# A change to a kernel

A Trainium2 kernel in Tile. Each change is traced through the code before it is run; then its result is given, and at the end why.

## The inputs

From the reference program:

~~~python
D_MODEL = 1024
BATCH = 1
SEQ = 512
DEPTH = 2
ATT_HEAD_DIM = 64
ATT_WIDTH = D_MODEL // 2
ATT_HEADS = ATT_WIDTH // ATT_HEAD_DIM
Q_BLOCK = 128
LRU_WIDTH = D_MODEL
LRU_BLOCK_DIM = 64
LRU_BLOCKS = LRU_WIDTH // LRU_BLOCK_DIM
LRU_CONV = 4
LRU_C = 8.0
RWKV_HEAD_DIM = 64
RWKV_WIDTH = D_MODEL // 2
RWKV_HEADS = RWKV_WIDTH // RWKV_HEAD_DIM
DECAY_LORA = 64
AAA_LORA = 64
GATE_LORA = 128
RWKV_GN_EPS = 64e-5
D_FF = ((8 * D_MODEL // 3 + 127) // 128) * 128
N_BRANCH = 3
N_SUB = 3
N_ADA = 3 * N_SUB
LN_EPS = 1e-5
DEEPNORM_ALPHA = (2 * DEPTH) ** 0.25
DEEPNORM_BETA = (8 * DEPTH) ** -0.25
ATT_COLS = 3 * ATT_WIDTH + ATT_HEADS
LRU_COLS = 2 * LRU_WIDTH
RWKV_COLS = 3 * RWKV_WIDTH + DECAY_LORA + AAA_LORA + GATE_LORA
GATE_COLS = N_BRANCH * D_MODEL
D_IN = ATT_COLS + LRU_COLS + RWKV_COLS + GATE_COLS
kernel_name = "hybrid_fox_rglru_rwkv7_macaron_deepnorm"
~~~

The reference program's inputs, by name, type and shape:

~~~text
x: float32 [1, 512, 1024]
c: float32 [1, 1024]
ada_w: float32 [2, 1024, 9216]
ada_b: float32 [2, 9216]
ln_g: float32 [2, 3, 1024]
ln_b: float32 [2, 3, 1024]
ffn_up: float32 [2, 2, 1024, 5632]
ffn_down: float32 [2, 2, 2816, 1024]
w_in: float32 [2, 1024, 8456]
fox_f_bias: float32 [2, 8]
lru_conv_w: float32 [2, 4, 1024]
lru_conv_b: float32 [2, 1024]
lru_ga_w: float32 [2, 16, 64, 64]
lru_ga_b: float32 [2, 1024]
lru_gx_w: float32 [2, 16, 64, 64]
lru_gx_b: float32 [2, 1024]
lru_lambda: float32 [2, 1024]
rwkv_mu: float32 [2, 1792]
rwkv_w0: float32 [2, 512]
rwkv_w2: float32 [2, 64, 512]
rwkv_a0: float32 [2, 512]
rwkv_a2: float32 [2, 64, 512]
rwkv_g2: float32 [2, 128, 512]
rwkv_k_k: float32 [2, 512]
rwkv_k_a: float32 [2, 512]
rwkv_r_k: float32 [2, 8, 64]
rwkv_gn_w: float32 [2, 512]
rwkv_gn_b: float32 [2, 512]
w_proj_a: float32 [2, 512, 1024]
w_proj_b: float32 [2, 1024, 1024]
w_proj_c: float32 [2, 512, 1024]
w_out: float32 [2, 1024, 1024]
~~~

## The kernel

This version passes the check below. Parts that the changes do not touch are left out, as marked.

~~~python
import math
from contextlib import ExitStack
import concourse.bass as bass
import concourse.tile as tile
from concourse import mybir
from concourse._compat import with_exitstack
from concourse.masks import make_identity
F32 = mybir.dt.float32
F32R = mybir.dt.float32r
AF = mybir.ActivationFunctionType
ALU = mybir.AluOpType
PSUM = bass.MemoryType.PSUM
P = 128
S = 512
D = 1024
DFF = 2816
NT = S // P
KB = D // P
ALPHA = 4 ** 0.25
LN_EPS = 1e-5
U8 = mybir.dt.uint8
I32 = mybir.dt.int32
H = 8
DH = 64
NC = S // 64
WBASE = {"raw": 3, "hi": 4}
WEXT = {"raw": 0, "hi": 5}
BANKS = {"g": 2, "s": 3, "r": 2, "c": 1}
WIDE = {"g": "ggrr", "s": "sssc"}
CHUNKS = (4, 4, 4, 5, 5)
GELU = math.sqrt(2 / math.pi)
EXPC = math.exp(-0.5)
GN_EPS = 64e-5
LRU_C = 8.0
GATED = 8
GBUF = 2
O_ATT, O_LRU, O_RWKV, O_GATE = 0, 1544, 3592, 5384
VECS = [("lru_conv_w", 32), ("lru_conv_b", 8), ("lru_ga_b", 8), ("lru_gx_b", 8), ("lru_lambda", 8),
        ("rwkv_mu", 14), ("rwkv_w0", 4), ("rwkv_a0", 4), ("rwkv_k_k", 4), ("rwkv_k_a", 4), ("rwkv_r_k", 4),
        ("rwkv_gn_w", 4), ("rwkv_gn_b", 4)]
HALVES = (("lru_ga_b", 8), ("lru_gx_b", 8), ("rwkv_w0", 4), ("rwkv_a0", 4))
class Trunk:
    def __init__(self, ctx, tc, a, out):
        self.tc, self.nc, self.a, self.out = tc, tc.nc, a, out
        self.bg = []
        self.n = 0
        self.on_pool = False
        self.wmode, self.wcount = "all", {"raw": -1, "hi": -1}
        self.cp = ctx.enter_context(tc.tile_pool(name="const", bufs=1))
        self.wp = ctx.enter_context(tc.tile_pool(name="weights", bufs=1))
        self.sp = ctx.enter_context(tc.tile_pool(name="small", bufs=3))
        self.pp = ctx.enter_context(tc.tile_pool(name="psum", bufs=1, space=PSUM))
        self.wide, self.turn = True, {"g": -1, "s": -1}
        self.dp = ctx.enter_context(tc.tile_pool(name="spill", bufs=1, space=bass.MemoryType.DRAM))
        self.xs = self.dp.tile([S, D], F32, name="xspill")
        self.gd = self.dp.tile([max(GATED, 1), P, S], F32, name="gspill")
        nc, cp = self.nc, self.cp
        self.hhi = cp.tile([P, KB, S], F32R, name="hhi")
        self.hlo = cp.tile([P, KB, S], F32R, name="hlo")
        self.ident = cp.tile([P, P], F32, name="ident")
        make_identity(nc, self.ident)
        self.ones = cp.tile([P, P], F32, name="ones")
        nc.vector.memset(self.ones, 1.0)
        self.mhalf = cp.tile([P, 8], F32, name="mhalf")
        nc.vector.memset(self.mhalf, -0.5)
    def masks(self):
        nc, cp = self.nc, self.cp
        with self.tc.tile_pool(name="mk", bufs=1) as mp:
            s = mp.tile([P, 64], I32, name="mk_s")
            t = mp.tile([P, 64], I32, name="mk_t")
            x = mp.tile([P, 64], I32, name="mk_x")
            e = mp.tile([P, 64], I32, name="mk_e")
            f = mp.tile([P, 64], I32, name="mk_f")
            nc.gpsimd.iota(s, pattern=[[0, 64]], base=0, channel_multiplier=1)
            nc.gpsimd.iota(t, pattern=[[1, 64]], base=0, channel_multiplier=0)
            nc.vector.tensor_scalar(out=s, in0=s, scalar1=63, scalar2=None, op0=ALU.bitwise_and)
            nc.vector.tensor_tensor(out=x, in0=s, in1=t, op=ALU.bitwise_xor)
            self.mq = cp.tile([P, 6, 64], U8, name="mq")
            self.mt = cp.tile([P, 6, 64], U8, name="mt")
            for l in range(6):
                nc.vector.tensor_scalar(out=e, in0=x, scalar1=l, scalar2=None, op0=ALU.arith_shift_right)
                nc.vector.tensor_scalar(out=e, in0=e, scalar1=1, scalar2=None, op0=ALU.is_equal)
                for pos, m in ((t, self.mq), (s, self.mt)):
                    nc.vector.tensor_scalar(out=f, in0=pos, scalar1=l, scalar2=1, op0=ALU.arith_shift_right,
                                            op1=ALU.bitwise_and)
                    nc.vector.tensor_tensor(out=f, in0=f, in1=e, op=ALU.bitwise_and)
                    nc.vector.tensor_copy(m[:, l, :], f)
            nc.vector.tensor_tensor(out=e, in0=t, in1=s, op=ALU.is_gt)
            nc.vector.tensor_tensor(out=f, in0=t, in1=s, op=ALU.is_ge)
            self.amask = cp.tile([P, 2, P], F32, name="amask")
            for par in range(2):
                r0, a0 = (0, 64) if par == 0 else (64, 0)
                nc.vector.tensor_copy(self.amask[:, par, r0 : r0 + 64], f)
                nc.vector.tensor_copy(self.amask[:, par, a0 : a0 + 64], e)
        self.id64 = cp.tile([P, 64], F32, name="id64")
        nc.vector.tensor_copy(self.id64[0:64], self.ident[0:64, 0:64])
        nc.vector.tensor_copy(self.id64[64:P], self.ident[64:P, 64:P])
        self.hones = cp.tile([P, P], F32, name="hones")
        nc.vector.memset(self.hones, 0.0)
        nc.vector.memset(self.hones[0:64, 0:64], 1.0)
        nc.vector.memset(self.hones[64:P, 64:P], 1.0)
        self.causal = cp.tile([P, P], F32, name="causal")
        nc.vector.memset(self.causal, 0.0)
        nc.gpsimd.affine_select(out=self.causal, in_=self.causal, pattern=[[-1, P]], compare_op=ALU.is_ge,
                                fill=-1e30, base=0, channel_multiplier=1)
    def nm(self, s):
        self.n += 1
        return f"{s}_{self.n}"
    def ps(self, tag):
        if self.wide:
            self.turn[tag] = i = (self.turn[tag] + 1) % 4
            tag = WIDE[tag][i]
        return self.pp.tile([P, 512], F32, tag=tag, bufs=BANKS[tag], name=self.nm("p" + tag))
    def open_res(self):
        self.res = ExitStack()
        self.lp = self.res.enter_context(self.tc.tile_pool(name=self.nm("res"), bufs=1, reuse_waits="tile"))
        self.xt = self.lp.tile([P, NT, D], F32, name=self.nm("xt"))
        self.gb = self.lp.tile([P, D], F32, name=self.nm("gb"))
        self.lng = self.lp.tile([P, D], F32, name=self.nm("lng"))
        self.lnb = self.lp.tile([P, D], F32, name=self.nm("lnb"))
    def slot(self, kind):
        nb, ne = WBASE[kind], WEXT[kind]
        if self.wmode == "base" or not ne:
            return self.wp, nb
        if self.wmode == "ext":
            return self.we, ne
        i = self.wcount[kind] = (self.wcount[kind] + 1) % (nb + ne)
        return (self.wp, nb) if i < nb else (self.we, ne)
    def open_we(self):
        self.wes = ExitStack()
        self.we = self.wes.enter_context(self.tc.tile_pool(name=self.nm("we"), bufs=1, reuse_waits="tile"))
        self.ap = self.we
    def raw(self, *aps):
        pool, n = self.slot("raw")
        t = pool.tile([P, 2048], F32, tag="raw", bufs=n, name=self.nm("raw"))
        views, o = [], 0
        for ap in aps:
            k, c = ap.shape[1], ap.shape[2]
            v = t[:, o : o + k * c].rearrange("p (k c) -> p k c", k=k)
            self.nc.sync.dma_start(out=v, in_=ap)
            views.append(v)
            o += k * c
        return views
    def split_w(self, v, pool=None, bufs=None):
        k, c = v.shape[1], v.shape[2]
        if pool is None:
            pool, bufs = self.slot("hi")
        hi = pool.tile([P, k, c], F32R, tag="hi", bufs=bufs, name=self.nm("hi"))
        lo = pool.tile([P, k, c], F32R, tag="lo", bufs=bufs, name=self.nm("lo"))
        self.nc.scalar.activation(hi, v, AF.Copy)
        eng = self.nc.gpsimd if self.on_pool else self.nc.vector
        eng.tensor_tensor(out=lo, in0=v, in1=hi.bitcast(F32), op=ALU.subtract)
        return hi, lo
    def mm3(self, ps, lhi, llo, rhi, rlo, start, stop):
        mm = self.nc.tensor.matmul
        mm(out=ps, lhsT=lhi, rhs=rhi, start=start, stop=False)
        mm(out=ps, lhsT=lhi, rhs=rlo, start=False, stop=False)
        mm(out=ps, lhsT=llo, rhs=rhi, start=False, stop=stop)
    def bg_step(self, n=1):
        for _ in range(n):
            while self.bg:
                try:
                    next(self.bg[0])
                    break
                except StopIteration:
                    self.bg.pop(0)
            if not self.bg:
                return
    def bg_drain(self):
        while self.bg:
            self.bg_step()
    def load_c(self):
        nc = self.nc
        c8 = self.lp.tile([P, D], F32, tag="tmp", bufs=1, name="c8")[0:KB, 0:P]
        nc.sync.dma_start(out=c8, in_=self.a["c"].rearrange("o (k p) -> (o k) p", p=P))
        ps = self.ps("s")
        nc.tensor.transpose(ps[:, 0:KB], c8, self.ident[0:KB, 0:KB])
        self.cact = self.cp.tile([P, KB], F32, name="cact")
        nc.scalar.activation(self.cact, ps[:, 0:KB], AF.Silu)
    def ada_start(self, l, v, acc):
        self.nc.gpsimd.memset(acc, 0.0)
        self.nc.sync.dma_start(out=acc[0:1, :], in_=self.a["ada_b"][l : l + 1, v * D : (v + 1) * D])
        return acc
    def ada(self, l, v, dst, add, mul, acc=None):
        nc = self.nc
        w = self.a["ada_w"][l, :, v * D : (v + 1) * D].rearrange("(k p) f -> p k f", p=P)
        acc = self.ada_start(l, v, self.ap.tile([P, D], F32, tag="acc", bufs=1, name=self.nm("acc"))) if acc is None else acc
        for kk in range(KB // 2):
            (r,) = self.raw(w[:, 2 * kk : 2 * kk + 2, :])
            for i in range(2):
                k = 2 * kk + i
                nc.vector.scalar_tensor_tensor(out=acc, in0=r[:, i, :], scalar=self.cact[:, k : k + 1], in1=acc,
                                               op0=ALU.mult, op1=ALU.add)
            yield
        ps = self.ps("s")
# ... lines 196 to 200 left out
    def spread(self, g):
        for h in range(2):
            ps = self.ps("s")
            for i in range(4):
                k = 4 * h + i
                self.nc.tensor.matmul(out=ps[:, i * P : (i + 1) * P], lhsT=g[:, k : k + 1].to_broadcast([P, P]),
                                      rhs=self.ident, start=True, stop=True)
            self.nc.vector.tensor_copy(self.gb[:, h * 512 : (h + 1) * 512], ps)
    def col(self, name):
        return self.cp.tile([P, KB], F32, tag=name, bufs=2, name=self.nm(name))
    def rstd(self, ssum, n, eps):
        w = ssum.shape[1]
        v = self.sp.tile([P, w], F32, tag=f"var{w}", bufs=3 if w == 1 else 2, name=self.nm("var"))
        self.nc.vector.tensor_scalar(out=v, in0=ssum, scalar1=1.0 / n, scalar2=eps, op0=ALU.mult, op1=ALU.add)
        r = self.sp.tile([P, w], F32, tag=f"rstd{w}", bufs=3 if w == 1 else 2, name=self.nm("rstd"))
        self.nc.gpsimd.tensor_tensor(out=r, in0=v, in1=self.mhalf[:, 0:w], op=ALU.pow)
        return r
    def stats(self, x, s):
        nc = self.nc
        nm = self.sp.tile([P, 1], F32, tag="nm", name=self.nm("nm"))
        nc.vector.tensor_scalar(out=nm, in0=s, scalar1=-1.0 / D, scalar2=None, op0=ALU.mult)
        junk = self.lp.tile([P, D], F32, tag="xn", bufs=2, name=self.nm("junk"))
        ss = self.sp.tile([P, 1], F32, tag="ss", name=self.nm("ss"))
        nc.scalar.activation(junk, x, AF.Square, bias=nm, accum_out=ss)
        return nm, self.rstd(ss, D, LN_EPS)
    def modulate(self, t, s, sub):
        self.affine(t, self.turned(self.normed(t, s), "s"), *self.mods[sub])
    def normed(self, t, s):
        nc = self.nc
        x = self.xt[:, t, :]
        nm, r = self.stats(x, s)
        nr = self.sp.tile([P, 1], F32, tag="nr", name=self.nm("nr"))
        nc.vector.tensor_tensor(out=nr, in0=nm, in1=r, op=ALU.mult)
        xn = self.lp.tile([P, D], F32, tag="xn", bufs=2, name=self.nm("xn"))
        nc.scalar.activation(xn, x, AF.Identity, bias=nr, scale=r)
        return xn
    def turned(self, xn, tag):
        pss = [self.ps(tag), self.ps(tag)]
        for k in range(KB):
            self.nc.tensor.transpose(pss[k // 4][:, k % 4 * P : (k % 4 + 1) * P], xn[:, k * P : (k + 1) * P], self.ident)
        return pss
    def affine(self, t, pss, sc1, sh, g):
        nc = self.nc
        hf = self.lp.tile([P, KB, P], F32, tag="hf", bufs=1, name=self.nm("hf"))
# ... lines 245 to 255 left out
    def load_ln(self, l, s):
        nc = self.nc
        nc.sync.dma_start(out=self.lng, in_=self.a["ln_g"][l, s : s + 1, :].broadcast_to([P, D]))
        nc.sync.dma_start(out=self.lnb, in_=self.a["ln_b"][l, s : s + 1, :].broadcast_to([P, D]))
    def finish(self, t, pss, nxt, add_alpha):
        nc = self.nc
        x = self.xt[:, t, :]
        tmp = self.lp.tile([P, D], F32, tag="tmp", bufs=1, name=self.nm("tmp"))
        s2 = self.sp.tile([P, 2], F32, tag="s2", name=self.nm("s2"))
# ... lines 265 to 269 left out
        s = self.sp.tile([P, 1], F32, tag="s", name=self.nm("s"))
# ... lines 271 to 273 left out
        s = self.sp.tile([P, 1], F32, tag="s", name=self.nm("s"))
# ... lines 275 to 282 left out
    def token_major(self, acc, lhs, rhs, first, last, kbs, by_tile, then=None):
        todo = [(t, k) for t in range(NT) for k in kbs] if by_tile else [(t, k) for k in kbs for t in range(NT)]
        for t, k in todo:
            tk = slice(t * P, (t + 1) * P)
            (ahi, alo), (whi, wlo) = lhs(k), rhs(k)
            for h in range(2):
                c = slice(h * 512, (h + 1) * 512)
                self.mm3(acc[t][h], ahi[:, tk], alo[:, tk], whi[:, 0, c], wlo[:, 0, c], k == first, k == last)
            if by_tile and k == last and t:
                then(t - 1)
        if by_tile:
            then(NT - 1)
    def accumulators(self, early):
        tags = [early] * 2 + ["g" if early == "s" else "s"] * 2
        return [[self.ps(tag), self.ps(tag)] for tag in tags]
    def ffn(self, l, f, sub, nxt, begin):
        nc = self.nc
        up = self.a["ffn_up"][l, f].rearrange("(k p) f -> p k f", p=P)
        down = self.a["ffn_down"][l, f].rearrange("(k p) f -> p k f", p=P)
        with self.tc.tile_pool(name=self.nm("ffn"), bufs=1, reuse_waits="tile") as fp:
            def up_load(b, n):
                u, g = (up[:, :, o + b * P : o + (b + n) * P] for o in (0, DFF))
                if n == 2:
                    (u,), (g,) = self.raw(u), self.raw(g)
                else:
                    u, g = self.raw(u, g)
                return [[r[:, :, i * P : (i + 1) * P] for r in (u, g)] for i in range(n)]
            def up_mm(pss, ws, a, b):
                for ps, w in zip(pss, ws):
                    self.gemm_part(ps, w, a, b)
            def up_act(pss, hi, lo):
                su = fp.tile([P, S], F32, tag="su", bufs=2, name=self.nm("su"))
                nc.scalar.activation(su, pss[0], AF.Silu)
                nc.vector.tensor_tensor(out=su, in0=pss[1], in1=su, op=ALU.mult)
                self.split_act(su, hi, lo)
            b0 = 0
            for c, n in enumerate(CHUNKS):
# ... lines 320 to 323 left out
                ahi = fp.tile([P, n, S], F32R, tag="ahi", name=self.nm("ahi"))
                alo = fp.tile([P, n, S], F32R, tag="alo", name=self.nm("alo"))
# ... lines 326 to 358 left out
                for j in range(0, n, 2):
                    m = min(2, n - j)
                    (r,) = self.raw(down[:, b0 + j : b0 + j + m, :])
                    for i in range(m):
                        if last and j + i == WEXT["hi"]:
# ... lines 364 to 367 left out
                def evict(t):
                    x = self.xt[:, t, :]
                    tmp = self.lp.tile([P, D], F32, tag="tmp", bufs=1, name=self.nm("tmp"))
                    for h in range(2):
                        cc = slice(h * 512, (h + 1) * 512)
                        nc.vector.tensor_tensor(out=tmp[:, cc], in0=acc[t][h], in1=self.gb[:, cc], op=ALU.mult)
                        nc.vector.scalar_tensor_tensor(out=x[:, cc], in0=x[:, cc], scalar=ALPHA if c == 0 else 1.0,
                                                       in1=tmp[:, cc], op0=ALU.mult, op1=ALU.add)
# ... lines 376 to 380 left out
    def load_vecs(self, l):
        nc, cp = self.nc, self.cp
        rows = sum(n for _, n in VECS)
        vcol = cp.tile([P, rows], F32, tag="vcol", bufs=2, name=self.nm("vcol"))
        self.voff = {}
        t = self.lp.tile([P, D], F32, tag="tmp", bufs=1, name=self.nm("vrow"))[0:rows, 0:P]
# ... lines 387 to 401 left out
        omu = cp.tile([P, 14], F32, tag="omu", bufs=2, name=self.nm("omu"))
        oka = cp.tile([P, 4], F32, tag="oka", bufs=2, name=self.nm("oka"))
# ... lines 404 to 406 left out
        half = cp.tile([P, 24], F32, tag="vhalf", bufs=2, name=self.nm("vhalf"))
# ... lines 408 to 414 left out
    def vec(self, name, i, n=1):
        o = self.voff[name] + i
        return self.vcol[:, o : o + n]
    def tanh_half(self, out, src, name, i):
        o = sum(n for k, n in HALVES[: [k for k, _ in HALVES].index(name)]) + i
        self.nc.scalar.activation(out, src, AF.Tanh, bias=self.vhalf[:, o : o + 1], scale=0.5)
    def softplus_neg(self, y, pool, tag):
        nc = self.nc
        shape = list(y.shape)
        T = lambda n: pool.tile(shape, F32, tag=tag + n, name=self.nm(tag + n))
# ... lines 425 to 437 left out
        nc.vector.tensor_tensor(out=p, in0=p, in1=e, op=ALU.add)
        return p
    def gemm_fm(self, w, ps):
        self.gemm_part(ps, self.split_w(w), 0, S)
    def gemm_part(self, ps, ws, a, b):
        hi, lo = ws
        for k in range(KB):
            self.mm3(ps[:, a:b], hi[:, k, :], lo[:, k, :], self.hhi[:, k, a:b], self.hlo[:, k, a:b], k == 0, k == KB - 1)
    def shift(self, ps, i, dst):
        nc = self.nc
        nc.scalar.activation(dst, ps, AF.Copy, scale=self.omu[:, i : i + 1])
        nc.vector.scalar_tensor_tensor(out=dst[:, 1:S], in0=ps[:, 0 : S - 1], scalar=self.vec("rwkv_mu", i),
                                       in1=dst[:, 1:S], op0=ALU.mult, op1=ALU.add)
    def split_act(self, src, hi, lo):
        self.nc.scalar.activation(hi, src, AF.Copy)
        self.nc.vector.tensor_tensor(out=lo, in0=src, in1=hi.bitcast(F32), op=ALU.subtract)
    def rwkv_pair(self, l, p, rp):
        nc = self.nc
        V = lambda name: self.vec("rwkv_" + name, p)
        Z = lambda n: rp.tile([P, S], F32, tag="z", bufs=7, name=self.nm(n))
        T1 = lambda n, shape: rp.tile(shape, F32, tag=n, bufs=1, name=self.nm(n))
# ... lines 459 to 461 left out
        w2a2, g2 = T1("w2a2", [P, P]), T1("g2", [P, P])
# ... lines 463 to 472 left out
        L = Z("L")
# ... lines 474 to 481 left out
        Pp = T1("Pp", [P, NC, 65])
# ... lines 483 to 493 left out
        rn = self.sp.tile([P, 8], F32, tag="rn", bufs=2, name=self.nm("rn"))
# ... lines 495 to 504 left out
        AR = T1("AR", [P, NT, 4, 64])
# ... lines 506 to 515 left out
        pc = self.sp.tile([P, NC], F32, tag="pc", bufs=2, name=self.nm("pc"))
# ... lines 517 to 532 left out
        UV = T1("UV", [P, NC, P])
# ... lines 534 to 540 left out
        KT = T1("KT", [P, NC, P])
# ... lines 542 to 552 left out
        AM = T1("AM", [P, 2, NC, P])
# ... lines 554 to 568 left out
        Q = T1("Q", [P, 8, 64])
        T, Y = (Z(n).rearrange("p (u c) -> p u c", u=8) for n in "TY")
        for m in (Q, T):
            nc.gpsimd.tensor_copy(m, self.id64.unsqueeze(1).to_broadcast([P, 8, 64]))
        HV = ((slice(0, 64), 1, 0), (slice(64, P), 0, 64))
        def xt(half, u):
            r, par, c0 = HV[half]
            return AM[r, u // 4, 2 * (u % 4) + par, c0 : c0 + 64]
        def rounds(lhs, rhs, w=64, o=0):
            ps = [self.ps("r"), self.ps("r")]
            rows = [slice(64 * half + o, 64 * half + o + w) for half in range(2)]
            for u in range(8):
                for half in range(2):
                    mm(out=ps[half][rows[half], u * w : (u + 1) * w], lhsT=lhs(half, u), rhs=rhs(half, u), start=True, stop=True)
            return [ps[half][rows[half], 0 : 8 * w].rearrange("p (u c) -> p u c", u=8) for half in range(2)]
        def pred(dst, mask, src):
            for half in range(2):
                r = HV[half][0]
                nc.vector.copy_predicated(dst[r], mask[r].unsqueeze(1).to_broadcast([64, 8, 64]), src[half])
        of = lambda m: (lambda half, u: m[HV[half][0], u, :])
# ... lines 589 to 619 left out
        S0, SP, UX = T1("S0", [P, P]), T1("SP", [P, P]), T1("UX", [P, P])
# ... lines 621 to 634 left out
            nc.vector.tensor_copy(UX[ru], px[ru])
            if c < NC - 1:
                ts(out=SP, in0=S0, scalar1=pc[:, c : c + 1], scalar2=None, op0=ALU.mult)
            for hh in range(2):
                mm(out=pu[ru, hh * 64 : hh * 64 + 64], lhsT=Q[ru, 4 * hh + t, :], rhs=UX[ru, hh * 64 : hh * 64 + 64],
                   start=True, stop=True)
            act(UV[ru, c, :], pu[ru], AF.Copy)
            for hh in range(2):
                mm(out=px[rv, hh * 64 : hh * 64 + 64], lhsT=AM[:, hh, c, cr : cr + 64],
                   rhs=UV[:, c, hh * 64 : hh * 64 + 64], start=False, stop=True, skip_group_check=True)
            if c < NC - 1:
                for hh in range(2):
                    r = slice(64 * hh, 64 * hh + 64)
                    mm(out=pst[r], lhsT=KT[:, c, hh * 64 : hh * 64 + 64], rhs=UV[:, c, hh * 64 : hh * 64 + 64],
                       start=True, stop=True)
                for hh in range(2):
                    r = slice(64 * hh, 64 * hh + 64)
                    stt(out=S0[r, r], in0=pst[r], scalar=pc[r, c : c + 1], in1=SP[r, r], op0=ALU.mult, op1=ALU.add)
            nc.vector.tensor_copy(Yt[rv, t, :], px[rv])
            yield
        y3 = Yt.rearrange("p t (h v) -> p (t h) v", h=2)
        sm = self.sp.tile([P, 8], F32, tag="gsum", bufs=2, name=self.nm("gsum"))
        nc.vector.tensor_reduce(out=sm, in_=y3, op=ALU.add, axis=mybir.AxisListType.X)
        ts(out=sm, in0=sm, scalar1=-1.0 / DH, scalar2=None, op0=ALU.mult)
        bc = lambda v: v.unsqueeze(2).to_broadcast([P, 8, DH])
        tt(out=y3, in0=y3, in1=bc(sm), op=ALU.add)
        yq = Z("yq")
        act(yq, Yt.rearrange("p t c -> p (t c)"), AF.Square)
        sv = self.sp.tile([P, 8], F32, tag="gvar", bufs=2, name=self.nm("gvar"))
        nc.vector.tensor_reduce(out=sv, in_=yq.rearrange("p (g v) -> p g v", v=DH), op=ALU.add, axis=mybir.AxisListType.X)
        rg = self.rstd(sv, DH, GN_EPS)
        tt(out=y3, in0=y3, in1=bc(rg), op=ALU.mult)
        yield
        py = self.ps("r")
        for t in range(NT):
            nc.tensor.transpose(py[:, t * P : (t + 1) * P], Yt[:, t, :], self.ident)
        o = Z("o")
        act(o, py, AF.Identity, bias=V("gn_b"), scale=V("gn_w"))
        tt(out=o, in0=o, in1=bv, op=ALU.add)
        pg = self.ps("r")
        mm(out=pg, lhsT=g2, rhs=self.sgl, start=True, stop=True)
        tt(out=self.rout[:, p, :], in0=o, in1=pg, op=ALU.mult)
        yield
    def fox_prelude(self, l, ap):
        nc = self.nc
        (w,) = self.raw(self.w_in[:, :, 1536:1544])
        hi, lo = self.split_w(w)
        fb = ap.tile([P, H], F32, tag="fbias", name=self.nm("fbias"))
        nc.scalar.dma_start(out=fb, in_=self.a["fox_f_bias"][l : l + 1, :].broadcast_to([P, H]))
        ps = self.ps("s")
        for k in range(KB):
            self.mm3(ps[0:H, :], hi[:, k, :], lo[:, k, :], self.hhi[:, k, :], self.hlo[:, k, :], k == 0, k == KB - 1)
        yf = ap.tile([P, S], F32, tag="e", bufs=2, name=self.nm("yf"))[0:H, :]
        nc.vector.tensor_copy(yf, ps[0:H, :])
        ps = self.ps("s")
        for t in range(NT):
            nc.tensor.transpose(ps[:, t * H : (t + 1) * H], yf[:, t * P : (t + 1) * P], self.ident[0:H, 0:H])
        y = ap.tile([P, NT, H], F32, tag="fy", name=self.nm("fy"))
        nc.vector.tensor_tensor(out=y, in0=ps[:, 0 : NT * H].rearrange("p (t h) -> p t h", t=NT),
                                in1=fb.unsqueeze(1).to_broadcast([P, NT, H]), op=ALU.add)
        sp = self.softplus_neg(y, ap, "fsp")
        ps = self.ps("s")
        for t in range(NT):
            nc.tensor.transpose(ps[0:H, t * P : (t + 1) * P], sp[:, t, :], self.ident)
        nF = ap.tile([P, S], F32, tag="e", bufs=2, name=self.nm("nF"))[0:H, :]
        ones = self.ones[0:H, 0:1].to_broadcast([H, S])
        nc.vector.tensor_tensor_scan(out=nF, data0=ones, data1=ps[0:H, :], initial=0.0, op0=ALU.mult, op1=ALU.add)
        nc.vector.tensor_scalar(out=nF, in0=nF, scalar1=8.0, scalar2=None, op0=ALU.mult)
        self.nF = self.dp.tile([H, S], F32, tag="nF", bufs=2, name=self.nm("nFd"))
        nc.sync.dma_start(out=self.nF, in_=nF)
    def fox_pair(self, l, p, ap):
        nc = self.nc
        mm = nc.tensor.matmul
        qs = ap.tile([P, S], F32, tag="q", bufs=1, name=self.nm("q"))
        ks = ap.tile([P, S], F32, tag="k", bufs=1, name=self.nm("k"))
        vs = ap.tile([P, NT, P], F32, tag="v", bufs=1, name=self.nm("v"))
        nc.scalar.activation(qs, self.gemm("aq", p), AF.Copy)
        yield 5.2
        nc.vector.tensor_copy(ks, self.gemm("ak", p))
        yield 5.2
        vf = ap.tile([P, S], F32, tag="e", bufs=2, name=self.nm("vf"))
        nc.vector.tensor_copy(vf, self.gemm("av", p))
        pv = self.ps("s")
        for t in range(NT):
            nc.tensor.transpose(pv[:, t * P : (t + 1) * P], vf[:, t * P : (t + 1) * P], self.ident)
        nc.scalar.activation(vs.rearrange("p t c -> p (t c)"), pv, AF.Copy)
        yield 5.2
        ot = ap.tile([P, NT, P], F32, tag="ot", bufs=1, name=self.nm("ot"))
        for hh in range(2):
            h = 2 * p + hh
            r = slice(64 * hh, 64 * hh + 64)
            fb = ap.tile([P, S], F32, tag="fb", bufs=2, name=self.nm("fb"))
            nc.sync.dma_start(out=fb, in_=self.nF[h : h + 1, :].broadcast_to([P, S]))
            yield 0.9
            for i in range(NT):
                n = i * P
                fm = ap.tile([P, P], F32, tag="fm", bufs=2, name=self.nm("fm"))
                nc.gpsimd.tensor_tensor(out=fm, in0=fb[:, n : n + P], in1=self.causal, op=ALU.add)
                sc = self.ps("s")
                mm(out=sc[:, 0 : n + P], lhsT=qs[r, n : n + P], rhs=ks[r, 0 : n + P], start=True, stop=True)
                e = ap.tile([P, S], F32, tag="e", bufs=2, name=self.nm("e"))
                m = self.sp.tile([P, 2], F32, tag="mx", name=self.nm("mx"))
                nc.vector.tensor_tensor_reduce(out=e[:, n : n + P], in0=sc[:, n : n + P], in1=fm, scale=0.125,
                                               scalar=-3e38, op0=ALU.add, op1=ALU.max, accum_out=m[:, 0:1])
                last = m[:, 0:1]
                if i:
                    nc.vector.tensor_tensor_reduce(out=e[:, 0:n], in0=sc[:, 0:n], in1=fb[:, 0:n], scale=0.125,
                                                   scalar=last, op0=ALU.add, op1=ALU.max, accum_out=m[:, 1:2])
                    last = m[:, 1:2]
                nm = self.sp.tile([P, 1], F32, tag="nmx", name=self.nm("nmx"))
                nc.vector.tensor_scalar(out=nm, in0=last, scalar1=-1.0, scalar2=None, op0=ALU.mult)
                rs = self.sp.tile([P, 1], F32, tag="rsum", name=self.nm("rsum"))
                nc.scalar.activation(e[:, 0 : n + P], e[:, 0 : n + P], AF.Exp, bias=nm, accum_out=rs)
                nc.vector.reciprocal(rs, rs)
                yield 0.2 * (i + 1)
                pt = self.ps("s")
                for j in range(i + 1):
                    nc.tensor.transpose(pt[:, j * P : (j + 1) * P], e[:, j * P : (j + 1) * P], self.ident)
                et = ap.tile([P, S], F32, tag="et", bufs=2, name=self.nm("et"))
                if i % 2:
                    nc.scalar.activation(et[:, 0 : n + P], pt[:, 0 : n + P], AF.Copy)
                else:
                    nc.vector.tensor_copy(et[:, 0 : n + P], pt[:, 0 : n + P])
                po = self.ps("s")
                for j in range(i + 1):
                    mm(out=po[:, 0:64], lhsT=et[:, j * P : (j + 1) * P], rhs=vs[:, j, hh * 64 : hh * 64 + 64],
                       start=j == 0, stop=j == i)
                nc.vector.tensor_scalar(out=ot[:, i, hh * 64 : hh * 64 + 64], in0=po[:, 0:64], scalar1=rs, scalar2=None,
                                        op0=ALU.mult)
                yield 0.25 * (i + 1)
        po = self.ps("s")
        for t in range(NT):
            nc.tensor.transpose(po[:, t * P : (t + 1) * P], ot[:, t, :], self.ident)
        nc.scalar.activation(self.aout[:, p, :], po, AF.Copy)
        yield 0.5
    def mix_branches(self, l):
        nc = self.nc
        w = self.w_in
        self.wide, self.on_pool = False, True
        with self.tc.tile_pool(name=self.nm("rk"), bufs=1, reuse_waits="tile") as rp:
            self.reset = rp.tile([P, S], F32, tag="reset", name=self.nm("reset"))
            nc.gpsimd.memset(self.reset, 1.0)
            nc.gpsimd.memset(self.reset.rearrange("p (c t) -> p c t", c=NC)[:, :, 0:1], 0.0)
            self.lora = rp.tile([P, S], F32, tag="lora", name=self.nm("lora"))
            self.sgl = rp.tile([P, S], F32, tag="sgl", name=self.nm("sgl"))
            self.pend, self.early = {}, {}
            first = (("wl", 0), ("gl", 0), ("k", 0), ("aq", 0))
            for i, key in enumerate(first):
                ps = self.ps("g" if i < 2 else "s")
                self.early[key] = (ps, self.split_w(self.wcols(*key)))
                self.gemm_part(*self.early[key], 0, 256)
            for key in first:
                self.gemm_part(*self.early[key], 256, S)
            for i, dst in ((0, self.lora), (1, self.sgl)):
                self.shift(self.gemm(("wl", "gl")[i], 0), 12 + i, dst)
            nc.scalar.activation(self.lora[0:64, :], self.lora[0:64, :], AF.Tanh)
            nc.scalar.activation(self.sgl, self.sgl, AF.Tanh, scale=0.5)
            nc.gpsimd.tensor_scalar(out=self.sgl, in0=self.sgl, scalar1=0.5, scalar2=0.5, op0=ALU.mult, op1=ALU.add)
            A = (x for p in range(4) for x in self.rwkv_pair(l, p, rp))
            C = self.gates(l, rp)
            na, steps, ng = 0, 4 * 37, 0
            done, total = 0.0, 4 * 28.0 + 8 * 12.3
            for B in (self.fox(l), self.lru(l)):
                for cost in B:
                    done += cost
                    while na < steps * done / total:
                        with self.tc.high_priority(30):
                            next(A, None)
                        na += 1
                    while ng < GATED * done / total:
                        next(C, None)
                        ng += 1
            for _ in A:
                na += 1
            for _ in C:
                pass
            self.asteps = na
    def gates(self, l, rp):
        for n in range(GATED):
            (w,) = self.raw(self.w_in[:, :, O_GATE + n * P : O_GATE + (n + 1) * P])
            ps = self.ps("g")
            self.gemm_fm(w, ps)
            g = rp.tile([P, S], F32, tag="gate", bufs=GBUF, name=self.nm("gate"))
            self.nc.scalar.activation(g, ps, AF.Tanh, scale=0.5)
            self.nc.scalar.dma_start(out=self.gd[n], in_=g)
            yield
    def rcol(self, key, p):
        o = {"k": O_RWKV + 512, "r": O_RWKV, "v": O_RWKV + 1024, "wl": O_RWKV + 1536, "gl": O_RWKV + 1664,
             "aq": 0, "ak": 512, "av": 1024}[key] + p * P
        return self.w_in[:, :, o : o + P]
    def wcols(self, key, p):
        if (key, p) not in self.pend:
            other = {"k": ("r", p), "aq": ("ak", p), "v": ("v", p + 1), "av": ("av", p + 1), "wl": ("gl", 0)}[key]
            self.pend[key, p], self.pend[other] = self.raw(self.rcol(key, p), self.rcol(*other))
        return self.pend.pop((key, p))
    def gemm(self, key, p):
        if (key, p) in self.early:
            return self.early.pop((key, p))[0]
        ps = self.ps("g")
        self.gemm_part(ps, self.split_w(self.wcols(key, p)), 0, S)
        return ps
    def fox(self, l):
        with self.tc.tile_pool(name=self.nm("at"), bufs=1, reuse_waits="tile") as ap:
            self.fox_prelude(l, ap)
            yield 3.0
            for p in range(4):
                yield from self.fox_pair(l, p, ap)
    def lru(self, l):
        nc = self.nc
        act, tt, stt = nc.scalar.activation, nc.vector.tensor_tensor, nc.vector.scalar_tensor_tensor
        with self.tc.tile_pool(name=self.nm("lru"), bufs=1, reuse_waits="tile") as lp:
            bds = [[lp.tile([P, P], F32, tag=f"bd{i}{g}", name=self.nm("bd")) for g in range(2)] for i in range(2)]
            for t in bds[0] + bds[1]:
                nc.gpsimd.memset(t, 0.0)
            tiny = lp.tile([P, 1], F32, tag="tiny", name=self.nm("tiny"))
            nc.vector.memset(tiny, 1e-35)
            sp = self.softplus_neg(self.vec("lru_lambda", 0, 8), lp, "lsp")
            half = [lp.tile([P, 8], F32, tag=t, name=self.nm(t)) for t in ("cnh", "cposh")]
            for h, c in zip(half, (-LRU_C / 2, LRU_C / 2)):
                nc.vector.tensor_scalar(out=h, in0=sp, scalar1=c, scalar2=None, op0=ALU.mult)
            Z = lambda n: lp.tile([P, S], F32, tag="z", bufs=10, name=self.nm(n))
            for jj in range(0, KB, 2):
                pair = []
                for j in (jj, jj + 1):
                    bd = bds[j % 2]
                    for g, name in enumerate(("lru_ga_w", "lru_gx_w")):
                        for hh in range(2):
                            r = slice(64 * hh, 64 * hh + 64)
                            nc.sync.dma_start(out=bd[g][r, r], in_=self.a[name][l, 2 * j + hh])
                    wx, wy = self.raw(self.w_in[:, :, O_LRU + j * P : O_LRU + (j + 1) * P],
                                      self.w_in[:, :, O_LRU + D + j * P : O_LRU + D + (j + 1) * P])
                    px = self.ps("g")
                    self.gemm_fm(wx, px)
                    xc = Z("xc")
                    cw = lambda i: self.vec("lru_conv_w", i * 8 + j)
                    act(xc, px, AF.Identity, bias=self.vec("lru_conv_b", j), scale=cw(3))
                    for d in (1, 2, 3):
                        stt(out=xc[:, d:S], in0=px[:, 0 : S - d], scalar=cw(3 - d), in1=xc[:, d:S], op0=ALU.mult, op1=ALU.add)
                    yield 5.2
                    py = self.ps("g")
                    self.gemm_fm(wy, py)
                    yield 5.2
                    ge = Z("ge")
                    act(ge, py, AF.Square)
                    nc.vector.tensor_scalar(out=ge, in0=ge, scalar1=GELU * 0.044715, scalar2=GELU, op0=ALU.mult, op1=ALU.add)
                    tt(out=ge, in0=ge, in1=py, op=ALU.mult)
                    act(ge, ge, AF.Tanh)
                    stt(out=ge, in0=ge, scalar=1.0, in1=py, op0=ALU.add, op1=ALU.mult)
                    pr, pi = self.ps("s"), self.ps("s")
                    nc.tensor.matmul(out=pr, lhsT=bd[0], rhs=xc, start=True, stop=True)
                    nc.tensor.matmul(out=pi, lhsT=bd[1], rhs=xc, start=True, stop=True)
                    t, i, a = Z("t"), Z("i"), Z("a")
                    self.tanh_half(t, pr, "lru_ga_b", j)
                    self.tanh_half(i, pi, "lru_gx_b", j)
                    act(a, t, AF.Exp, bias=half[0][:, j : j + 1], scale=half[0][:, j : j + 1])
                    act(t, t, AF.Tanh, bias=half[1][:, j : j + 1], scale=half[1][:, j : j + 1])
                    stt(out=i, in0=i, scalar=1.0, in1=xc, op0=ALU.add, op1=ALU.mult)
                    a2 = xc
                    act(a2, a, AF.Square)
                    stt(out=t, in0=a2, scalar=1.0, in1=t, op0=ALU.add, op1=ALU.mult)
                    pair.append((j, ge, t, i, a))
                    yield 1.9
                for j, ge, t, i, a in pair:
                    act(t, t, AF.Sqrt, bias=tiny, scale=1.0 / 16)
                for j, ge, t, i, a in pair:
                    tt(out=i, in0=i, in1=t, op=ALU.mult)
                    nc.vector.tensor_tensor_scan(out=i, data0=a, data1=i, initial=0.0, op0=ALU.mult, op1=ALU.add)
                    nc.gpsimd.tensor_tensor(out=self.bout[:, j, :], in0=i, in1=ge, op=ALU.mult)
    def mix_merge(self, l):
        nc = self.nc
        br = ((self.a["w_proj_a"], 4, self.aout), (self.a["w_proj_b"], 8, self.bout), (self.a["w_proj_c"], 4, self.rout))
        self.wide, self.on_pool = True, False
        with self.tc.tile_pool(name=self.nm("mg"), bufs=1, reuse_waits="tile") as mp:
            m = mp.tile([P, KB, S], F32, tag="m", name=self.nm("m"))
            self.ap = mp
            for b, (wp, n, src) in enumerate(br):
                wp = wp[l].rearrange("(k p) f -> p k f", p=P)
                hi = [mp.tile([P, S], F32R, tag="ohi", bufs=8, name=self.nm("ohi")) for k in range(n)]
                lo = [mp.tile([P, S], F32R, tag="olo", bufs=8, name=self.nm("olo")) for k in range(n)]
                for k in range(n):
                    self.split_act(src[:, k, :], hi[k], lo[k])
                for jj in range(0, KB, 2):
                    c2 = slice(jj * P, (jj + 2) * P)
                    early = b * KB + jj < GATED
                    if not early:
                        (wg,) = self.raw(self.w_in[:, :, O_GATE + b * D + jj * P : O_GATE + b * D + (jj + 2) * P])
                    (wo,) = self.raw(wp[:, :, c2])
                    for i in range(2):
                        j = jj + i
                        ci = slice(i * P, (i + 1) * P)
                        g = mp.tile([P, S], F32, tag="gate", bufs=3, name=self.nm("gate"))
                        if early:
                            nc.sync.dma_start(out=g, in_=self.gd[b * KB + j])
                        else:
                            pg = self.ps("g")
                            self.gemm_fm(wg[:, :, ci], pg)
                            nc.scalar.activation(g, pg, AF.Tanh, scale=0.5)
                        po = self.ps("g")
                        whi, wlo = self.split_w(wo[:, :, ci])
                        for k in range(n):
                            self.mm3(po, whi[:, k, :], wlo[:, k, :], hi[k], lo[k], k == 0, k == n - 1)
                        if b == 0:
                            nc.vector.scalar_tensor_tensor(out=m[:, j, :], in0=g, scalar=1.0, in1=po, op0=ALU.add, op1=ALU.mult)
                        else:
                            nc.vector.scalar_tensor_tensor(out=g, in0=g, scalar=1.0, in1=po, op0=ALU.add, op1=ALU.mult)
                            nc.vector.tensor_tensor(out=m[:, j, :], in0=m[:, j, :], in1=g, op=ALU.add)
                        self.bg_step()
            for j in range(KB):
                nc.scalar.activation(self.hhi[:, j, :], m[:, j, :], AF.Copy, scale=0.5)
                nc.vector.scalar_tensor_tensor(out=self.hlo[:, j, :], in0=m[:, j, :], scalar=0.5,
                                               in1=self.hhi[:, j, :].bitcast(F32), op0=ALU.mult, op1=ALU.subtract)
    def mixer(self, l, nxt):
        nc = self.nc
        self.wmode = "base"
        self.vcol, self.omu, self.oka, self.vhalf = self.vecs[l]
        self.w_in = self.a["w_in"][l].rearrange("(k p) f -> p k f", p=P)
        with self.tc.tile_pool(name=self.nm("mix"), bufs=1, reuse_waits="tile") as self.mp:
            T = lambda n, k: self.mp.tile([P, k, S], F32, tag=n, name=self.nm(n))
            self.aout, self.rout, self.bout = T("aout", 4), T("rout", 4), T("bout", 8)
            self.mix_branches(l)
            self.mix_merge(l)
        self.open_res()
        self.open_we()
        self.load_ln(l, 1)
        for t in range(NT):
            nc.scalar.dma_start(out=self.xt[:, t, :], in_=self.xs[t * P : (t + 1) * P, :])
        wo = self.a["w_out"][l].rearrange("(k p) f -> p k f", p=P)
        self.bg_drain()
        self.spread(self.mods[l, 1][2])
        self.wmode = "ext"
        with self.tc.tile_pool(name=self.nm("wx"), bufs=1, reuse_waits="tile") as xp:
            acc = self.accumulators("s")
            ws = []
            for k in range(0, KB, 2):
                (r,) = self.raw(wo[:, k : k + 2, :])
                ws += [self.split_w(r[:, i : i + 1, :], *((xp, KB - WEXT["hi"]) if k + i >= WEXT["hi"] else ()))
                       for i in range(2)]
            self.token_major(acc, lambda k: (self.hhi[:, k, :], self.hlo[:, k, :]), lambda k: ws[k], 0, KB - 1,
                             range(KB), True, lambda t: self.finish(t, acc[t], nxt, ALPHA))
        self.wmode = "base"
    def ada_job(self, l, sub, accs=(None, None)):
        sh, sc1, g = self.col("sh"), self.col("sc1"), self.col("gate")
        yield from self.ada(l, 3 * sub, sh, 0.0, 1.0, accs[0])
        yield from self.ada(l, 3 * sub + 1, sc1, 1.0, 1.0, accs[1])
        self.mods[l, sub] = (sc1, sh, g)
        yield from self.ada(l, 3 * sub + 2, g, 0.0, 1.0 if sub == 1 else 0.5)
        self.ready.add((l, sub))
    def run(self, plan):
        nc = self.nc
        self.mods, self.ready, self.vecs = {}, set(), {}
        self.open_res()
        self.open_we()
        l, sub = plan[0]
        self.load_c()
        accs = [self.ada_start(l, 3 * sub + i, self.lp.tile([P, D], F32, tag=tag, bufs=1, name=self.nm("acc")))
# ... lines 990 to 993 left out
        for t in range(NT):
            s = self.sp.tile([P, 1], F32, tag="s", name=self.nm("s"))
            junk = self.lp.tile([P, D], F32, tag="xn", bufs=2, name=self.nm("junk"))
# ... lines 997 to 1029 left out
_INS = ["x", "c", "ada_w", "ada_b", "ln_g", "ln_b", "ffn_up", "ffn_down", "w_in", "fox_f_bias",
# ... lines 1031 to 1033 left out
DEPTH = 2
PLAN = [(l, s) for l in range(DEPTH) for s in range(3)]
@with_exitstack
def trunk(ctx: ExitStack, tc: tile.TileContext, a, out, plan=PLAN):
    Trunk(ctx, tc, a, out).run(plan)
def kernel(**inputs):
# ... lines 1040 to 1044 left out
    for name in _INS:
        v = np.ascontiguousarray(inputs[name])
        arrays[f"in_{name}_dram"] = v
        a[name] = nc.dram_tensor(f"in_{name}_dram", v.shape, mybir.dt.from_np(v.dtype), kind="ExternalInput").ap()
    out = nc.dram_tensor("out_0_dram", (S, D), F32, kind="ExternalOutput").ap()
    with tile.TileContext(nc) as tc:
        trunk(tc, a, out)
    r = run_bass_kernel_spmd(nc, [arrays], core_ids=[0])
    return r.results[0]["out_0_dram"].reshape(1, S, D)
~~~

## The check

Each version is built for the chip and then run in the instruction-level simulator with its race detector on. The run must end, and the outputs must be finite and agree with the reference within bounds. A version can fail by a data race, a semaphore race, a deadlock, NaN or inf, wrong values, a read of memory that it has not written, or a refusal by the build. The simulator fills memory that was never written with NaN and refuses most reads of bytes that still belong to an earlier tile. Tile gives a tile its slot at its first write; tiles of one tag take their slots in the order in which the code first writes them, while other ready work may be reordered; a deadlock over slots is found when the kernel is built.

## Change 1, to the kernel above

~~~diff
--- before.py
+++ after.py
@@ -32,7 +32,7 @@
 EXPC = math.exp(-0.5)
 GN_EPS = 64e-5
 LRU_C = 8.0
-GATED = 8
+GATED = 24
 GBUF = 2
 O_ATT, O_LRU, O_RWKV, O_GATE = 0, 1544, 3592, 5384
 VECS = [("lru_conv_w", 32), ("lru_conv_b", 8), ("lru_ga_b", 8), ("lru_gx_b", 8), ("lru_lambda", 8),
@@ -792,7 +792,7 @@
             nc.gpsimd.tensor_scalar(out=self.sgl, in0=self.sgl, scalar1=0.5, scalar2=0.5, op0=ALU.mult, op1=ALU.add)
             A = (x for p in range(4) for x in self.rwkv_pair(l, p, rp))
             C = self.gates(l, rp)
-            na, steps, ng = 0, 4 * 37, 0
+            na, steps, ng = 0, 4 * 39, 0
             done, total = 0.0, 4 * 28.0 + 8 * 12.3
             for B in (self.fox(l), self.lru(l)):
                 for cost in B:
~~~

### Trace

1. The diff, in order.
 - `GATED = 8` becomes 24. This sizes DRAM tile `gd`, the loop in `gates`, the pacing `while ng < GATED * done / total`, and `early` in `mix_merge`. Tags touched: `raw`, `hi`, `lo`, `gate`, PSUM `g` and, through `WIDE` in the merge, `r`.
 - `steps` goes from 148 to 156. This paces `next(A, None)` and so moves the RWKV instructions relative to fox, lru and gates.

2. Indices. `gd` becomes [24, 128, 512] F32, 6,291,456 bytes of DRAM. Gate n reads columns from 5384 + 128n; n = 23 ends at 8456. `D_IN` = 1544 + 2048 + 1792 + 3072 = 8456, so this stays in bounds. Closed.

3. Does the merge read what was written? `early = b * KB + jj < GATED` reaches 16 + 6 = 22 < 24, so it is always true and `wg` is never used. `gd[b * KB + j]` covers 0..23, and the gate weights omitted from the merge had the same column, `O_GATE + b * D + j * P`. The final `for _ in C` empties the generator before the merge. Every block has a writer, and Tile orders the DRAM write and read. Closed.

4. SBUF: `gate` keeps `bufs=GBUF` = 2 in `rk` and 3 in `mg`. No growth.

5. Extra A steps: `next(A, None)` tolerates exhaustion and the remainder loop finishes A. No use of `self.asteps` is printed. No count is lost.

6. The `raw` slots. In the mixer `self.wmode = "base"`, so `slot("raw")` returns `self.wp, 3`: three slots. `wcols` loads two matrices into one raw tile and keeps the second view in `self.pend`. That slot stays held until the second view is split. Question: can three held tiles meet a fourth load?

7. Start. `first` loads wl/gl, k0/r0 and aq0/ak0. wl and gl are both consumed there; r0 and ak0 remain pending. The rwkv_pair lines with its projections are partly omitted, but `wcols` fixes the pairing: `"v": ("v", p + 1)`. Once v0 is taken, the tile V01 is held until pair 1 takes v1. Likewise `av` for p = 0 holds AV01 until fox pair 1 takes av1.

8. Fox costs. The prelude gives 3.0. A pair gives 15.6 + 2 * (0.9 + 2.0 + 2.5) + 0.5 = 26.9. `total` = 112 + 98.4 = 210.4.
 - done 3.0: 24 * 3 / 210.4 = 0.34, gate 0; A has taken 3 steps.
 - done 8.2: 0.94, none. done 13.4: 1.53, gate 1, after ak0 was popped.
 - done 18.6: 2.12, gate 2; V01 and AV01 are held, the third slot serves it.
 - done 29.9 (end of pair 0): 3.41, so ng = 4.

9. Fox pair 1. `self.gemm("aq", 1)` loads Q1 holding aq1 and ak1, then `yield 5.2` makes done = 35.1. A advances first: 156 * 35.1 / 210.4 = 26.02, so 27 steps. Pair 0's closing stretch alone has eight chunk yields and two more, and pacing allots 39 steps a pair, so pair 0 should be well past its v projection and pair 1 not begun. V01 is held. Then 24 * 35.1 / 210.4 = 842.4 / 210.4 = 4.0038, above 4, so gate 4 is emitted here.

10. Gate 4 calls `self.raw(...)`. Its DMA is the first write of a new raw tile, and the slots hold V01 (v1 unread), AV01 (av1 unread) and Q1 (ak1 unread). Could one of those readers run ahead? Each goes through `split_w`, which first writes `hi` and `lo` tiles. `gemm("ak", 1)`, av1 and v1 come later in code than gate 4's `gemm_fm`, and tiles of tag `hi` are first written in code order. Gate 4's `hi` needs its raw data, the raw data needs a slot, and every slot needs a split behind gate 4's `hi`. That is a cycle.

11. Test of this count against the passing constant. With 8, the window from 29.9 to 35.1 gives 1.14 and 1.33: ng is already 2, so no gate falls inside it. A stands at 25 steps, inside pair 0, and issues no load there if its projections are done. The old value leaves the window empty; the model agrees with it.

12. Other windows. Pair 2 (56.8 to 62.0): gate 7 enters at 7.07, with AV01 already freed and A at 46 steps, probably past v1. Pair 3 (83.7 to 88.9): gate 10 enters at 10.14, holding Q3 and AV23; with A at 66 steps, V01 is already freed and a slot is left. During lru no fox view is pending. None of these is as tight.

13. Weighing. Data values and indices hold up. The gate load between aq1 and ak1 meets a full set of three raw slots and a circular wait. One unseen element is the exact place of v0's load in rwkv_pair. The forecast is a slot deadlock found at build.

Verdict before the run: it deadlocks (chance of passing: 8 in 100).

### Result

The version deadlocked.

~~~text
DeadlockException: Deadlock detected!
Tile Pp_1055_6131 (needed by I-6132, InstMemset from kernel.py::483) is waiting for a slot of tag 'Pp' of pool 'rk_485' (bufs=1); all of that tag's slots are held by Pp_783_4775.
Tile raw_711_4406 (needed by I-4407, InstDMACopy from kernel.py::140) is waiting for a slot of tag 'raw' of pool 'weights' (bufs=3); all of that tag's slots are held by raw_549_3576, raw_575_3727, raw_698_4297.
Tile fm_770_4740 (needed by I-4741, InstTensorTensor from kernel.py::732) is waiting for a slot of tag 'fm' of pool 'at_504' (bufs=2); all of that tag's slots are held by fm_745_4659, fm_754_4678.
Tile fb_912_5445 (needed by I-5446, InstDMACopy from kernel.py::727) is waiting for a slot of tag 'fb' of pool 'at_504' (bufs=2); all of that tag's slots are held by fb_741_4646, fb_798_4823.
Tile S0_1248_7125 (needed by I-7129, InstMemset from kernel.py::622) is waiting for a slot of tag 'S0' of pool 'rk_485' (bufs=1); all of that tag's slots are held by S0_994_5759.
Tile UV_1109_6338 (needed by I-6339, InstMemset from kernel.py::534) is waiting for a slot of tag 'UV' of pool 'rk_485' (bufs=1); all of that tag's slots are held by UV_850_5017.
Tile Q_1161_6512 (needed by I-6515, InstTensorCopy from kernel.py::572) is waiting for a slot of tag 'Q' of pool 'rk_485' (bufs=1); all of that tag's slots are held by Q_871_5119.
Tile g2_1045_6081 (needed by I-6084, InstDMACopy from kernel.py::466) is waiting for a slot of tag 'g2' of pool 'rk_485' (bufs=1); all of that tag's slots are held by g2_761_4692.
Tile w2a2_1292_7443 (needed by I-7445, InstDMACopy from kernel.py::464) is waiting for a slot of tag 'w2a2' of pool 'rk_485' (bufs=1); all of that tag's slots are held by w2a2_1044_6080.
If the tiles on a line above must be live at the same time, raise bufs= for their tag or give some of them another tag.
  line 1050, in kernel: with tile.TileContext(nc) as tc:
~~~

## Trying a fix

Step 10 found it: raw_711, gate 4's load, waits while raw_549, raw_575 and raw_698 fill the three `raw` slots with unread second views. A gate needs a free slot; lru's `wy`, held across a yield, takes one more, so gates must wait until `self.pend` is below two.

~~~diff
--- before.py
+++ after.py
@@ -802,5 +802,5 @@
                             next(A, None)
                         na += 1
-                    while ng < GATED * done / total:
+                    while ng < GATED * done / total and len(self.pend) < 2:
                         next(C, None)
                         ng += 1
~~~

Each `pend` entry holds one raw tile. With at most one entry, lru's unread `wy` and a gate make three, so a paced gate always finds a slot; postponed gates catch up later or in `for _ in C`, before the merge. No space is added. The remaining risks are RWKV loads at the 4 * 39 pacing and left-out lines that hold a PSUM `g` bank across a yield; at the printed costs, both look unlikely. Chance of passing: 86 in 100.

The patched version passed the check.

The run confirms that the pacing guard removes the build deadlock; the patched version was not run on a chip. It cures the fault and moves some gate loads to later places in the code. The cause says "gates must wait until `self.pend` is below two", but in fox, with no `wy` held, two parked views leave the third slot free. A fourth `raw` slot, at 8 KiB per partition, is no way out as the pools stand: those open during lru leave less than that of about 208 KiB.

## Why change 1 failed

The deciding rule is Tile's: tiles of one tag are first written in code order. Gate 4's `hi` therefore comes ahead of the `hi` tiles through which `split_w` reads the parked halves, and no scheduling can lift those reads over it. Before the change the bound at that yield was 8 * 35.1 / 210.4 = 1.33, with ng already 2, so no gate load fell there.

On a chip. The build stops while the instructions are being ordered, so no program exists and nothing reaches a chip.

The trace in hindsight. Steps 9 and 10 decided it, and both hold: 3.0 + 26.9 + 5.2 = 35.1 and 24 * 35.1 / 210.4 = 4.0038. The step 11 contrast recounts too. Step 9's "V01 is held" rested on omitted `rwkv_pair` lines and on 39 paced steps a pair; three holders in the message support it, though it does not name their contents. The extra A pacing from 148 to 156 does not enter the gate count. Step 12 counts only fox views for lru. It leaves out the views that RWKV may have parked in `self.pend`, and `wy`, which stays unread across a yield. Its windows were not run with the unguarded pacing, since the build stopped at an earlier load.

To carry over. When a change makes a paced generator load more often, count the slots of the shared tag held by parked halves at each new load, and check whether the reads that free them stand behind that load in code order.
